# A change to a kernel

A Trainium2 kernel in Tile. Each change is traced through the code before it is run; then its result is given, and at the end why.

## The inputs

From the reference program:

~~~python
D_MODEL = 1024
BATCH = 1
SEQ = 2048
DEPTH = 1
DEC_BATCH = 1
DEC_SEQ = 64
PAST_LEN = 1024
CHUNK = 64
D_POOL = D_MODEL // 2
N_POOL_GROUPS = 4
POOL_GROUP = D_POOL // N_POOL_GROUPS
POOL_WINDOWS = (2, 4, 8, 16)
POOL_BUF = max(POOL_WINDOWS) - 1
D_LSTM = D_MODEL - D_POOL
N_HEADS = 4
HEAD_DIM = D_LSTM // N_HEADS
D_MIX = D_POOL + D_LSTM
D_IN = D_POOL + 4 * D_LSTM + 2 * N_HEADS
D_FF = 2816
CONV_W = 3
CONV_BUF = CONV_W - 1
EPS = 1e-6
kernel_name = 'hymba_pool_mlstm_convffn_stream'
_drawn_inputs = setup_inputs
def setup_inputs(seed: int = 0) -> dict:
    key = jax.random.key(seed)
    ks = jax.random.split(key, 32)
    f32 = jnp.float32
    nrm = lambda k, s, sc: jax.random.normal(k, s, f32) * sc
    b_i = nrm(ks[0], (DEPTH, N_HEADS), 0.1)
    b_f = jnp.linspace(3.0, 6.0, N_HEADS, dtype=f32)[None, :] + nrm(ks[1], (DEPTH, N_HEADS), 0.1)
    return {
        'x_prompt': nrm(ks[2], (BATCH, SEQ, D_MODEL), 1.0),
        'x_sample': nrm(ks[3], (DEC_BATCH, DEC_SEQ, D_MODEL), 1.0),
        'state_pool': nrm(ks[4], (DEPTH, DEC_BATCH, POOL_BUF, D_POOL), 1.0),
        'state_mlstm_C': nrm(ks[5], (DEPTH, DEC_BATCH, N_HEADS, HEAD_DIM, HEAD_DIM), 0.1),
        'state_mlstm_n': nrm(ks[6], (DEPTH, DEC_BATCH, N_HEADS, HEAD_DIM), 0.1),
        'state_mlstm_m': jax.random.uniform(ks[7], (DEPTH, DEC_BATCH, N_HEADS), f32, 0.0, 1.0),
        'state_conv': nrm(ks[8], (DEPTH, DEC_BATCH, CONV_BUF, 2 * D_FF), 1.0),
        'c_prompt': nrm(ks[9], (BATCH, D_MODEL), 1.0),
        'c_sample': nrm(ks[10], (DEC_BATCH, D_MODEL), 1.0),
        'w_ada': nrm(ks[11], (DEPTH, D_MODEL, 6 * D_MODEL), 0.5 * D_MODEL ** -0.5),
        'b_ada': nrm(ks[12], (DEPTH, 6 * D_MODEL), 0.01),
        'g_norm1': 1.0 + nrm(ks[13], (DEPTH, D_MODEL), 0.05),
        'w_in': nrm(ks[14], (DEPTH, D_MODEL, D_IN), D_MODEL ** -0.5),
        'b_gate': jnp.concatenate([b_i, b_f], -1),
        'w_pool': nrm(ks[15], (DEPTH, N_POOL_GROUPS, POOL_GROUP, POOL_GROUP), POOL_GROUP ** -0.5),
        's_pool': 1.0 + nrm(ks[16], (DEPTH, D_POOL), 0.05),
        'g_head': 1.0 + nrm(ks[17], (DEPTH, D_LSTM), 0.05),
        'w_out': nrm(ks[18], (DEPTH, D_MIX, D_MODEL), D_MIX ** -0.5),
        'g_norm2': 1.0 + nrm(ks[19], (DEPTH, D_MODEL), 0.05),
        'w_up': nrm(ks[20], (DEPTH, D_MODEL, 2 * D_FF), D_MODEL ** -0.5),
        'w_conv': nrm(ks[21], (DEPTH, CONV_W, 2 * D_FF), CONV_W ** -0.5),
        'b_conv': nrm(ks[22], (DEPTH, 2 * D_FF), 0.01),
        'w_down': nrm(ks[23], (DEPTH, D_FF, D_MODEL), D_FF ** -0.5),
        'g_final': 1.0 + nrm(ks[24], (D_MODEL,), 0.05),
    }
def setup_inputs(seed=0):
    import zlib
    import numpy as np
    out = dict(_drawn_inputs(seed))
    spreads = {}
    factors = {'state_pool': 3.271,
     'state_mlstm_m': 7.52,
     's_pool': 5.561,
     'g_head': 8.0,
     'b_conv': 34.177,
     'state_conv': 4.354}
    for name, (base, spread) in spreads.items():
        noise = np.random.default_rng([zlib.crc32(name.encode()), seed]).standard_normal(out[name].shape)
        drawn = base * np.exp(spread * noise) if base else spread * noise
        out[name] = __import__('jax').numpy.asarray(drawn.astype(out[name].dtype))
    for name, factor in factors.items():
        out[name] = (out[name] * factor).astype(out[name].dtype)
    return out
~~~

## The kernel

This version passes the check below.

~~~python
from contextlib import ExitStack
import numpy as np
import concourse.bass as bass
import concourse.tile as tile
from concourse import mybir
from concourse._compat import with_exitstack
F32 = mybir.dt.float32
F32R = mybir.dt.float32r
AF = mybir.ActivationFunctionType
ALU = mybir.AluOpType
PSUM = bass.MemoryType.PSUM
DRAM = bass.MemoryType.DRAM
P = 128
D = 1024
KD = D // P
TP, TS = 2048, 64
NTOK = TP + TS
GT = 512
NG = TP // GT
TMAX = GT + TS
NF = 22
PARTS = ((0, 8), (8, 16), (16, 22))
EPS = 1e-6
HD = 128
NH = 4
VC = (256, 264)
WN = 4 * 264
NEG = -1.0e30
V_G1, V_G2, V_GF, V_SP, V_GH = 0, 8, 16, 24, 28
V_BC, V_WC, V_BA, V_CP, V_SC = 32, 76, 208, 256, 272
NV = 360
C_ID, C_L127, C_L63, C_CNT = 0, 128, 256, 384
NCST = 448
@with_exitstack
def tile_layer(ctx: ExitStack, tc: tile.TileContext, xT, vecs, cst, rst, rowv, w_ada, w_qkou, w_v, w_pool,
               w_out, w_up, w_down, st_C, st_pool, yT, o_pool, o_C, o_m, o_conv):
    nc = tc.nc
    act, dve, pool, pe = nc.scalar, nc.vector, nc.gpsimd, nc.tensor
    cp = ctx.enter_context(tc.tile_pool(name="cp", bufs=1))
    wp = ctx.enter_context(tc.tile_pool(name="wp", bufs=3))
    hl = ctx.enter_context(tc.tile_pool(name="hl", bufs=2))
    sp = ctx.enter_context(tc.tile_pool(name="sp", bufs=7))
    sm = ctx.enter_context(tc.tile_pool(name="sm", bufs=2))
    pm = ctx.enter_context(tc.tile_pool(name="pm", bufs=4, space=PSUM))
    p2 = ctx.enter_context(tc.tile_pool(name="p2", bufs=4, space=PSUM))
    dr = ctx.enter_context(tc.tile_pool(name="dr", bufs=1, space=DRAM))
    def mm_ps():
        return pm.tile([P, 512], F32, tag="mm", name="mm")
    def m2_ps():
        return p2.tile([P, 512], F32, tag="m2", name="m2")
    def scr():
        return sp.tile([P, TMAX], F32, tag="scr", name="scr")
    bg = ([], [], [])
    def tick(i=0):
        q = bg[i]
        while q:
            try:
                next(q[0])
                return
            except StopIteration:
                q.pop(0)
    def drain(*which):
        for i in which or (0, 1, 2):
            while bg[i]:
                tick(i)
    V = cp.tile([P, NV], F32, tag="V", name="V")
    nc.sync.dma_start(out=V, in_=vecs)
    C = cp.tile([P, NCST], F32, tag="C", name="C")
    nc.sync.dma_start(out=C, in_=cst[:, :NCST])
    RST = cp.tile([4, TMAX], F32, tag="RST", name="RST")
    nc.sync.dma_start(out=RST, in_=rst)
    RV = cp.tile([4, 3], F32, tag="RV", name="RV")
    nc.sync.dma_start(out=RV, in_=rowv)
    ident = C[:, C_ID:C_ID + P]
    ones = cp.tile([P, P], F32, tag="ones", name="ones")
    pool.memset(ones, 1.0)
    half = cp.tile([P, 8], F32, tag="half", name="half")
    pool.memset(half, -0.5)
    ones_r = cp.tile([P, P], F32R, tag="ones_r", name="ones_r")
    dve.tensor_copy(ones_r, ones)
    ident_r = cp.tile([P, P], F32R, tag="ident_r", name="ident_r")
    dve.tensor_copy(ident_r, ident)
    MOD = cp.tile([P, 6, KD, 2], F32, tag="MOD", name="MOD")
    G1 = cp.tile([P, KD, 2], F32, tag="G1", name="G1")
    G2 = cp.tile([P, KD, 2], F32, tag="G2", name="G2")
    GH = cp.tile([P, NH], F32, tag="GH", name="GH")
    dve.tensor_scalar(out=GH, in0=V[:, V_GH:V_GH + NH], scalar1=0.5, scalar2=None, op0=ALU.mult)
    CA = cp.tile([P, KD, 2], F32, tag="CA", name="CA")
    act.activation(CA.rearrange("p k s -> p s k"),
                   V[:, V_CP:V_CP + 16].rearrange("p (s k) -> p s k", s=2), AF.Silu)
    MR = cp.tile([P, 256], F32, tag="MR", name="MR")
    pool.memset(MR, 0.0)
    def modcol(m):
        return lambda k, s: MOD[:, m, k, s:s + 1]
    sh1, gt1, sh2, gt2 = modcol(0), modcol(2), modcol(3), modcol(5)
    def ada(m):
        ps = mm_ps()
        for k in range(KD):
            raw = wp.tile([P, WN], F32, tag="raw", name="raw")
            nc.sync.dma_start(out=raw[:, :1024], in_=w_ada[m, k])
            for j in range(4):
                pe.matmul(ps[32 * j:32 * j + 2, :256], CA[:, k, :], raw[:, j * 256:(j + 1) * 256],
                          start=(k == 0), stop=(k == KD - 1))
            yield
        for j in range(4):
            if j % 2 == 0:
                act.activation(MR[32 * j:32 * j + 2, :], ps[32 * j:32 * j + 2, :256], AF.Copy)
            else:
                dve.tensor_copy(MR[32 * j:32 * j + 2, :], ps[32 * j:32 * j + 2, :256])
        yield
        pt = m2_ps()
        for n in range(2):
            pe.transpose(pt[:, n * P:(n + 1) * P], MR[:, n * P:(n + 1) * P], ident)
        dst = MOD[:, m].rearrange("p (j n) s -> p j n s", n=2)
        bia = V[:, V_BA + m * 8:V_BA + (m + 1) * 8].rearrange("p (j n) -> p j n", n=2)
        for n in range(2):
            src = pt[:, n * P:(n + 1) * P].rearrange("p (j t) -> p j t", t=32)
            dve.tensor_tensor(out=dst[:, :, n, :], in0=src[:, :, 0:2],
                              in1=bia[:, :, n].unsqueeze(2).broadcast_to([P, 4, 2]), op=ALU.add)
        if m in (1, 4):
            Gt, v0 = (G1, V_G1) if m == 1 else (G2, V_G2)
            dve.scalar_tensor_tensor(out=Gt, in0=MOD[:, m], scalar=1.0,
                                     in1=V[:, v0:v0 + 8].unsqueeze(2).broadcast_to([P, KD, 2]),
                                     op0=ALU.add, op1=ALU.mult)
        yield
    class Grp:
        pass
    groups = []
    for g in range(NG):
        o = Grp()
        o.g, o.t0 = g, g * GT
        o.last = g == NG - 1
        o.T = TMAX if o.last else GT
        o.blks = [(0, 288), (288, 576)] if o.last else [(0, GT)]
        o.segs = [(0, GT, 0)] + ([(GT, TMAX, 1)] if o.last else [])
        o.chunks = [(c * P, P, 0) for c in range(4)] + ([(GT, TS, 1)] if o.last else [])
        o.tsegs = [(0, 4, P, 0)] + ([(4, 5, TS, 1)] if o.last else [])
        o.pieces = []
        for bi, (lo, hi) in enumerate(o.blks):
            for (a, b, s) in o.segs:
                l, h = max(lo, a), min(hi, b)
                if l < h:
                    o.pieces.append((bi, l - lo, h - lo, l, h, s))
        groups.append(o)
    U_ORDER = (3, 2, 1, 0)
    stream = []
    for g in range(NG):
        stream += [(w_v[hv][kh], 4 * VC[hv]) for hv in range(2) for kh in range(2)]
        stream += [(w_qkou[b + hd], 1024) for hd in range(NH) for b in (4, 8, 12)]
        stream += [(w_qkou[gi], 1024) for gi in U_ORDER]
        stream += [(w_out[n], 1024) for n in range(KD)]
    for g in range(NG):
        for (f0, f1_) in PARTS:
            for f in range(f0, f1_):
                stream += [(w_up[f], 1024), (w_up[NF + f], 1024)]
            stream += [(w_down[n, :, f0 * P:f1_ * P], (f1_ - f0) * P) for n in range(KD)]
    ready = []
    pos = [0]
    def fetch():
        if pos[0] < len(stream):
            src, n = stream[pos[0]]
            pos[0] += 1
            raw = wp.tile([P, WN], F32, tag="raw", name="raw")
            nc.sync.dma_start(out=raw[:, :n], in_=src)
            wh = wp.tile([P, WN], F32R, tag="wh", name="wh")
            act.activation(wh[:, :n], raw[:, :n], AF.Copy)
            wl = wp.tile([P, WN], F32R, tag="wl", name="wl")
            dve.tensor_tensor(out=wl[:, :n], in0=raw[:, :n], in1=wh[:, :n].bitcast(F32), op=ALU.subtract)
            ready.append((wh, wl))
    def get_w():
        while len(ready) < 2:
            n = len(ready)
            fetch()
            if len(ready) == n:
                break
        return ready.pop(0)
    PASSES = ((0, 0), (0, 1), (1, 0))
    def gemm(ps, W, mv, o, ks=None, first=True, last=True, order=None, late=None):
        order = order or list(range(len(mv)))
        ks = ks or order
        for k in ks:
            if late is not None and k == late:
                drain(0, 2)
            for pi, (a, b) in enumerate(PASSES):
                for bi, (lo, hi) in enumerate(o.blks):
                    pe.matmul(ps[bi][:, :hi - lo], W[a][:, k * P:(k + 1) * P], mv[k][:, b, lo:hi],
                              start=(k == order[0] and pi == 0), stop=(k == order[-1] and pi == 2))
            if order.index(k) % 2 == 1:
                tick(0)
        tick(1)
        tick(2)
    def hl_tile(k):
        return hl.tile([P, 2, TMAX], F32R, tag=f"hl{k}", name=f"hl{k}")
    def split(dst, src, w):
        act.activation(dst[:, 0, :w], src, AF.Copy)
        dve.tensor_tensor(out=dst[:, 1, :w], in0=src, in1=dst[:, 0, :w].bitcast(F32), op=ALU.subtract)
    def sq_acc(ssum, src, T, first):
        if first:
            act.activation(ssum[:, :T], src, AF.Square)
        else:
            s = scr()
            act.activation(s[:, :T], src, AF.Square)
            pool.tensor_tensor(out=ssum[:, :T], in0=ssum[:, :T], in1=s[:, :T], op=ALU.add)
    def ssum_tile():
        return sp.tile([P, TMAX], F32, tag="ssum", name="ssum", bufs=1)
    def rstd_cols(ssum, o, out):
        ps = m2_ps()
        for ti, (lo, n, s) in enumerate(o.chunks):
            pe.matmul(ps[:n, ti:ti + 1], ssum[:, lo:lo + n], ones[:, 0:1], start=True, stop=True)
        for (a, b, n, s) in o.tsegs:
            dve.tensor_scalar(out=out[:n, a:b], in0=ps[:n, a:b], scalar1=1.0 / D, scalar2=EPS,
                              op0=ALU.mult, op1=ALU.add)
            pool.tensor_tensor(out=out[:n, a:b], in0=out[:n, a:b], in1=half[:n, :b - a], op=ALU.pow)
    def bcast(rs, o, box):
        rb = sp.tile([P, TMAX], F32, tag="rb", name="rb", bufs=1)
        dg = scr()
        dh = sp.tile([P, TMAX], F32R, tag="scr", name="dh")
        dl = sp.tile([P, TMAX], F32R, tag="scr", name="dl")
        for (a, b, n, s) in o.tsegs:
            lo = a * P
            w = (b - a) * n
            v = dg[:n, lo:lo + w].rearrange("p (t c) -> p t c", c=n)
            dve.tensor_tensor(out=v, in0=ident[:n, :n].unsqueeze(1).broadcast_to([n, b - a, n]),
                              in1=rs[:n, a:b].unsqueeze(2).broadcast_to([n, b - a, n]), op=ALU.mult)
            act.activation(dh[:n, lo:lo + w], dg[:n, lo:lo + w], AF.Copy)
            dve.tensor_tensor(out=dl[:n, lo:lo + w], in0=dg[:n, lo:lo + w], in1=dh[:n, lo:lo + w].bitcast(F32),
                              op=ALU.subtract)
        yield
        yield
        for (a, b, n, s) in o.tsegs:
            lo = a * P
            w = (b - a) * n
            ps = m2_ps()
            pe.matmul(ps[:, :w], ones_r[:n, :], dh[:n, lo:lo + w], start=True, stop=False)
            pe.matmul(ps[:, :w], ones_r[:n, :], dl[:n, lo:lo + w], start=False, stop=True)
            act.activation(rb[:, lo:lo + w], ps[:, :w], AF.Copy)
        box.append(rb)
        yield
    def modulate(dst, x, k, rb, G, sh, o):
        t = scr()
        for (a, b, s) in o.segs:
            dve.scalar_tensor_tensor(out=t[:, a:b], in0=x[:, a:b], scalar=G[:, k, s:s + 1], in1=rb[:, a:b],
                                     op0=ALU.mult, op1=ALU.mult)
            act.activation(dst[:, 0, a:b], t[:, a:b], AF.Identity, bias=sh(k, s))
            dve.scalar_tensor_tensor(out=dst[:, 1, a:b], in0=t[:, a:b], scalar=sh(k, s),
                                     in1=dst[:, 0, a:b].bitcast(F32), op0=ALU.add, op1=ALU.subtract)
    x2d = dr.tile([KD, P, NTOK], F32, tag="x2d", name="x2d")
    RS2 = cp.tile([P, NG, 5], F32, tag="RS2", name="RS2")
    with ExitStack() as actx:
        a1 = actx.enter_context(tc.tile_pool(name="a1", bufs=1))
        a2 = actx.enter_context(tc.tile_pool(name="a2", bufs=2))
        def load_x(k, o):
            x = scr()
            nc.sync.dma_start(out=x[:, :o.T], in_=xT[k, :, o.t0:o.t0 + o.T])
            return x
        def norm1(o, box):
            ssum = ssum_tile()
            for k in range(KD):
                x = load_x(k, o)
                sq_acc(ssum, x[:, :o.T], o.T, k == 0)
                if k % 4 == 3:
                    yield
            yield
            rs = sm.tile([P, 5], F32, tag="rs", name="rs")
            rstd_cols(ssum, o, rs)
            yield
            yield
            yield from bcast(rs, o, box)
        def norm1_apply(o, box, h):
            for k in range(KD):
                x = load_x(k, o)
                d = hl_tile(k)
                modulate(d, x, k, box[0], G1, sh1, o)
                h.append(d)
                yield
        box, h = [], []
        bg[0].append(norm1(groups[0], box))
        tick(0)
        tick(0)
        bg[1].append(ada(1))
        drain(1)
        drain(0)
        bg[1].append(ada(0))
        drain(1)
        bg[0].append(norm1_apply(groups[0], box, h))
        drain(0)
        WPO = a1.tile([P, 4, P], F32, tag="WPO", name="WPO")
        nc.sync.dma_start(out=WPO, in_=w_pool)
        mask_r = a1.tile([P, 512], F32R, tag="mask_r", name="mask_r")
        E_r = a1.tile([36, NH, P], F32R, tag="E_r", name="E_r")
        for (dst, c0, np_) in ((mask_r, 0, P), (E_r.rearrange("p h n -> p (h n)"), 512, 36)):
            t = scr()
            nc.sync.dma_start(out=t[:np_, :512], in_=cst[:np_, NCST + c0:NCST + c0 + 512])
            dve.tensor_copy(dst, t[:np_, :512])
        R4 = a1.tile([P, TMAX], F32, tag="R4", name="R4")
        pool.memset(R4, 0.0)
        RHL = a1.tile([36, TMAX], F32R, tag="RHL", name="RHL")
        pool.memset(RHL.bitcast(F32), 0.0)
        M = a1.tile([4, TMAX + 2], F32, tag="M", name="M")
        pool.memset(M[:, 0:1], 0.0)
        dve.tensor_copy(M[:, GT + 1:GT + 2], RV[:, 2:3])
        CS = a1.tile([P, 2, NH, 129], F32, tag="CS", name="CS")
        pool.memset(CS[:, 0], 0.0)
        nc.sync.dma_start(out=CS[:, 1], in_=st_C)
        UH = a1.tile([P, 2, 4, 16], F32, tag="UH", name="UH")
        pool.memset(UH[:, 0], 0.0)
        nc.sync.dma_start(out=UH[:, 1], in_=st_pool)
        PO = a1.tile([P, 2, 4, 15], F32, tag="PO", name="PO")
        def proj_v(o, h):
            nt = len(o.chunks)
            va = a1.tile([P, 5, NH, 129], F32, tag="va", name="va")
            pool.memset(va[:, :, :, 128:129], 1.0)
            gt = sm.tile([P, 5, 8], F32, tag="gt", name="gt")
            for hv in range(2):
                cols = VC[hv]
                ps = [mm_ps() if ti < 4 else m2_ps() for ti in range(nt)]
                for kh in range(2):
                    W = get_w()
                    for ti, (lo, n, s) in enumerate(o.chunks):
                        for k4 in range(4):
                            for pi, (a, b) in enumerate(PASSES):
                                pe.matmul(ps[ti][:n, :cols], h[4 * kh + k4][:, b, lo:lo + n],
                                          W[a][:, k4 * cols:(k4 + 1) * cols],
                                          start=(kh == 0 and k4 == 0 and pi == 0),
                                          stop=(kh == 1 and k4 == 3 and pi == 2))
                        tick(0)
                    tick(1)
                for ti, (lo, n, s) in enumerate(o.chunks):
                    if hv == 1:
                        dve.tensor_copy(gt[:n, ti, :], ps[ti][:n, 256:264])
                    act.activation(va[:n, ti, 2 * hv:2 * hv + 2, 0:128],
                                   ps[ti][:n, :256].rearrange("p (h v) -> p h v", v=128), AF.Copy)
            return va, gt
        def gate_rows(o, gt, cols):
            T = o.T
            ir, z = scr(), scr()
            for (a, b, n, s) in o.tsegs:
                pi_, pf_ = m2_ps(), m2_ps()
                for ti in range(a, b):
                    c0 = (ti - a) * n
                    pe.transpose(pi_[:4, c0:c0 + n], gt[:n, ti, 0:4], ident[:n, :n])
                    pe.transpose(pf_[:4, c0:c0 + n], gt[:n, ti, 4:8], ident[:n, :n])
                w = (b - a) * n
                act.activation(ir[:4, a * P:a * P + w], pi_[:4, :w], AF.Identity, bias=RV[:, 0:1])
                dve.tensor_scalar(out=z[:4, a * P:a * P + w], in0=pf_[:4, :w], scalar1=RV[:, 1:2], scalar2=None,
                                  op0=ALU.add)
            e = scr()
            dve.scalar_tensor_tensor(out=e[:4, :T], in0=z[:4, :T], scalar=-1.0, in1=z[:4, :T],
                                     op0=ALU.mult, op1=ALU.max)
            act.activation(e[:4, :T], e[:4, :T], AF.Exp, scale=-1.0)
            act.activation(e[:4, :T], e[:4, :T], AF.Ln, bias=1.0)
            lf = z
            dve.scalar_tensor_tensor(out=lf[:4, :T], in0=z[:4, :T], scalar=0.0, in1=e[:4, :T],
                                     op0=ALU.min, op1=ALU.subtract)
            b_ = scr()
            dve.tensor_tensor_scan(out=b_[:4, :T], data0=RST[:, :T], data1=lf[:4, :T], initial=0.0,
                                   op0=ALU.mult, op1=ALU.add)
            mo = [1, GT + 2]
            for (a, b, s) in o.segs:
                w = b - a
                m0 = mo[s]
                if s == 0 and o.g > 0:
                    dve.tensor_copy(M[:, 0:1], M[:, GT:GT + 1])
                dve.tensor_tensor_scan(out=M[:, m0:m0 + w], data0=lf[:4, a:b], data1=ir[:4, a:b],
                                       initial=M[:, m0 - 1:m0], op0=ALU.add, op1=ALU.max)
            cc = e
            dve.tensor_tensor(out=cc[:4, :T], in0=ir[:4, :T], in1=b_[:4, :T], op=ALU.subtract)
            act.activation(R4[0:4, :T], cc[:4, :T], AF.Copy)
            r = ir
            for (a, b, n, s) in o.tsegs:
                lo, w, m0 = a * P, (b - a) * n, mo[s]
                dve.tensor_tensor(out=r[:4, lo:lo + w], in0=b_[:4, lo:lo + w], in1=M[:, m0:m0 + w], op=ALU.subtract)
                act.activation(R4[64:68, lo:lo + w], M[:, m0:m0 + w], AF.Copy, scale=-1.0)
                def v3(ap):
                    return ap.rearrange("p (t c) -> p t c", c=n)
                mp = v3(M[:, m0 - 1:m0 - 1 + w])[:, :, 0:1].broadcast_to([4, b - a, n])
                dve.tensor_tensor(out=v3(R4[32:36, lo:lo + w]), in0=v3(r[:4, lo:lo + w]), in1=mp, op=ALU.add)
                rl = v3(r[:4, lo:lo + w])[:, :, n - 1:n].broadcast_to([4, b - a, n])
                dve.tensor_tensor(out=v3(R4[96:100, lo:lo + w]), in0=v3(cc[:4, lo:lo + w]), in1=rl, op=ALU.add)
            act.activation(RHL[0:4, :T], r[:4, :T], AF.Copy)
            dve.tensor_tensor(out=RHL[32:36, :T], in0=r[:4, :T], in1=RHL[0:4, :T].bitcast(F32), op=ALU.subtract)
            for _ in range(7):
                yield
            CL = sm.tile([P, 5, 4, 4], F32, tag="CL", name="CL")
            GL = sm.tile([P, 20], F32, tag="GL", name="GL")
            for (a, b, n, s) in o.tsegs:
                pt = m2_ps()
                for ti in range(a, b):
                    pe.transpose(pt[:n, (ti - a) * P:(ti - a + 1) * P], R4[:, ti * P:ti * P + n], ident)
                for qn in range(4):
                    src = pt[:n, :(b - a) * P].rearrange("p (t c) -> p t c", c=P)[:, :, 32 * qn:32 * qn + 4]
                    if qn == 0:
                        dve.tensor_copy(CL[:n, a:b, qn, :], src)
                    else:
                        act.activation(CL[:n, a:b, qn, :], src, AF.Exp)
            yield
            yield
            pb = m2_ps()
            for (a, b, n, s) in o.tsegs:
                sel = C[:n, (C_L127 if s == 0 else C_L63):][:, :P]
                pe.matmul(pb[:, 4 * a:4 * b], sel, CL[:n, a:b, 1, :], start=True, stop=True)
            dve.tensor_copy(GL[:, :4 * len(o.chunks)], pb[:, :4 * len(o.chunks)])
            cols += [CL, GL]
            yield
        def evac(o, ps, dst, fn, **kw):
            for bi, (lo, hi) in enumerate(o.blks):
                act.activation(dst[:, lo:hi], ps[bi][:, :hi - lo], fn, **kw)
        def proj(o, h):
            W = get_w()
            ps = [mm_ps() for _ in o.blks]
            gemm(ps, W, h, o)
            return ps
        def proj_qko(o, h):
            q = a2.tile([P, TMAX], F32, tag="q", name="q")
            evac(o, proj(o, h), q, AF.Copy)
            k = a2.tile([P, TMAX], F32, tag="k", name="k")
            evac(o, proj(o, h), k, AF.Copy, scale=HD ** -0.5)
            th = a2.tile([P, TMAX], F32, tag="th", name="th")
            evac(o, proj(o, h), th, AF.Tanh, scale=0.5)
            return q, k, th
        def lstm(o, hd, qko, va, cols, mix):
            T = o.T
            q, k, th = qko
            CL, GL = cols
            at = a2.tile([P, TMAX], F32, tag="at", name="at")
            kw = a2.tile([P, 5, P], F32, tag="kw", name="kw")
            nd = a2.tile([P, 5, 129], F32, tag="nd", name="nd")
            for (a, b, n, s) in o.tsegs:
                lo, w = a * P, (b - a) * n
                pr = m2_ps()
                pe.matmul(pr[:n, :w], E_r[:, hd, :n], RHL[:, lo:lo + w], start=True, stop=False)
                pe.matmul(pr[:n, :w], ident_r[:n, :n], mask_r[:n, :w], start=False, stop=True)
                for ti in range(a, b):
                    c0 = (ti - a) * n
                    act.activation(at[:n, ti * P:ti * P + n], pr[:n, c0:c0 + n], AF.Exp, bias=CL[:n, ti, 0, hd:hd + 1])
            yield
            for (a, b, n, s) in o.tsegs:
                lo, w = a * P, (b - a) * n
                pk = m2_ps()
                for ti in range(a, b):
                    pe.transpose(pk[:n, (ti - a) * P:(ti - a + 1) * P], k[:, ti * P:ti * P + n], ident)
                dve.tensor_tensor(out=kw[:n, a:b, :], in0=pk[:n, :(b - a) * P].rearrange("p (t c) -> p t c", c=P),
                                  in1=CL[:n, a:b, 3, hd:hd + 1].broadcast_to([n, b - a, P]), op=ALU.mult)
            yield
            for (a, b, n, s) in o.tsegs:
                lo, w = a * P, (b - a) * n
                pq = m2_ps()
                for ti in range(a, b):
                    c0 = (ti - a) * n
                    pe.matmul(pq[:n, c0:c0 + n], k[:, ti * P:ti * P + n], q[:, ti * P:ti * P + n],
                              start=True, stop=True)
                dve.tensor_tensor(out=at[:n, lo:lo + w], in0=at[:n, lo:lo + w], in1=pq[:n, :w], op=ALU.mult)
            yield
            yield
            sq = sm.tile([P, 5], F32, tag="sq", name="sq")
            for ti, (lo, n, s) in enumerate(o.chunks):
                pc = p2.tile([P, 3, 129], F32, tag="m2", name="pc")
                pe.matmul(pc[:, 2, :], kw[:n, ti, :], va[:n, ti, hd, :], start=True, stop=True)
                pe.matmul(pc[:n, 1, :], q[:, lo:lo + n], CS[:, s, hd, :], start=True, stop=True)
                pe.matmul(pc[:n, 0, :], at[:n, lo:lo + n], va[:n, ti, hd, :], start=True, stop=True)
                dve.scalar_tensor_tensor(out=CS[:, s, hd, :], in0=CS[:, s, hd, :],
                                         scalar=GL[:, ti * 4 + hd:ti * 4 + hd + 1], in1=pc[:, 2, :],
                                         op0=ALU.mult, op1=ALU.add)
                act.activation(nd[:n, ti, :], pc[:n, 0, :], AF.Copy)
                dve.scalar_tensor_tensor(out=nd[:n, ti, :], in0=pc[:n, 1, :], scalar=CL[:n, ti, 1, hd:hd + 1],
                                         in1=nd[:n, ti, :], op0=ALU.mult, op1=ALU.add)
                jk = sm.tile([P, P], F32, tag="jk", name="jk")
                act.activation(jk[:n, :], nd[:n, ti, 0:128], AF.Square, accum_out=sq[:n, ti:ti + 1])
                yield
            dd = sm.tile([P, 5], F32, tag="dd", name="dd")
            rc = sm.tile([P, 5], F32, tag="rc", name="rc")
            sf = sm.tile([P, 5], F32, tag="sf", name="sf")
            for (a, b, n, s) in o.tsegs:
                den = nd[:n, a:b, 128]
                dve.scalar_tensor_tensor(out=dd[:n, a:b], in0=den, scalar=-1.0, in1=den, op0=ALU.mult, op1=ALU.max)
                dve.tensor_tensor(out=dd[:n, a:b], in0=dd[:n, a:b], in1=CL[:n, a:b, 2, hd], op=ALU.max)
                dve.reciprocal(out=rc[:n, a:b], in_=dd[:n, a:b])
                dve.tensor_tensor(out=sf[:n, a:b], in0=rc[:n, a:b], in1=rc[:n, a:b], op=ALU.mult)
                dve.scalar_tensor_tensor(out=sf[:n, a:b], in0=sq[:n, a:b], scalar=1.0 / HD, in1=sf[:n, a:b],
                                         op0=ALU.mult, op1=ALU.mult)
                dve.tensor_scalar(out=sf[:n, a:b], in0=sf[:n, a:b], scalar1=EPS, scalar2=None, op0=ALU.add)
                pool.tensor_tensor(out=sf[:n, a:b], in0=sf[:n, a:b], in1=half[:n, :b - a], op=ALU.pow)
                dve.tensor_tensor(out=sf[:n, a:b], in0=sf[:n, a:b], in1=rc[:n, a:b], op=ALU.mult)
                hs = nd[:n, a:b, 0:128]
                dve.tensor_tensor(out=hs, in0=hs, in1=sf[:n, a:b].unsqueeze(2).broadcast_to([n, b - a, P]),
                                  op=ALU.mult)
            yield
            yield
            yield
            hp = scr()
            for (a, b, n, s) in o.tsegs:
                lo, w = a * P, (b - a) * n
                ph = m2_ps()
                for ti in range(a, b):
                    c0 = (ti - a) * n
                    pe.transpose(ph[:, c0:c0 + n], nd[:n, ti, 0:128], ident[:n, :n])
                act.activation(hp[:, lo:lo + w], ph[:, :w], AF.Copy, scale=GH[:, hd:hd + 1])
            dve.scalar_tensor_tensor(out=hp[:, :T], in0=th[:, :T], scalar=1.0, in1=hp[:, :T],
                                     op0=ALU.add, op1=ALU.mult)
            split(mix, hp[:, :T], T)
            yield
        UE = 16 + GT + 16 + TS
        def poolmix(o, gi, ps, mix):
            w = 2 << gi
            u = a1.tile([P, UE], F32, tag="u", name="u")
            s1 = a1.tile([P, UE], F32, tag="s1", name="s1")
            s2 = a1.tile([P, UE], F32, tag="s2", name="s2")
            E = UE if o.last else 16 + GT
            pool.tensor_copy(u[:, 0:16], UH[:, 0, gi, :])
            uo = (16, GT + 32)
            for (bi, pa, pb, a, b, s) in o.pieces:
                d0 = uo[s] + a - (GT if s else 0)
                act.activation(u[:, d0:d0 + b - a], ps[bi][:, pa:pb], AF.Copy)
            if o.last:
                pool.tensor_copy(u[:, 16 + GT:32 + GT], UH[:, 1, gi, :])
                pool.tensor_copy(PO[:, 0, gi, :], u[:, GT + 1:GT + 16])
                pool.tensor_copy(PO[:, 1, gi, :], u[:, UE - 15:UE])
            else:
                pool.tensor_copy(UH[:, 0, gi, :], u[:, GT:GT + 16])
            cur, sh, st = u, 1, 1
            bufs = [s1, s2]
            for i in range(gi + 1):
                nx = bufs[i % 2]
                pool.tensor_tensor(out=nx[:, st:E], in0=cur[:, st:E], in1=cur[:, st - sh:E - sh], op=ALU.add)
                cur = nx
                sh *= 2
                st += sh
            df = scr()
            for (a, b, s) in o.segs:
                d0 = uo[s]
                n = b - a
                if o.g == 0:
                    dve.tensor_tensor(out=df[:, 0:16], in0=cur[:, 16:32],
                                      in1=C[:, C_CNT + 16 * gi:C_CNT + 16 * gi + 16], op=ALU.mult)
                    dve.tensor_tensor(out=df[:, 0:16], in0=df[:, 0:16], in1=u[:, 16:32], op=ALU.subtract)
                    a, d0, n = 16, 32, n - 16
                dve.scalar_tensor_tensor(out=df[:, a:b], in0=cur[:, d0:d0 + n], scalar=1.0 / w, in1=u[:, d0:d0 + n],
                                         op0=ALU.mult, op1=ALU.subtract)
            yield
            sc = V[:, V_SP + gi:V_SP + gi + 1]
            for (lo, hi) in o.blks:
                pp = m2_ps()
                pe.matmul(pp[:, :hi - lo], WPO[:, gi, :], df[:, lo:hi], start=True, stop=True)
                act.activation(mix[:, 0, lo:hi], pp[:, :hi - lo], AF.Copy, scale=sc)
                dve.scalar_tensor_tensor(out=mix[:, 1, lo:hi], in0=pp[:, :hi - lo], scalar=sc,
                                         in1=mix[:, 0, lo:hi].bitcast(F32), op0=ALU.mult, op1=ALU.subtract)
            yield
        def stat2(o, ssum):
            yield
            yield
            rstd_cols(ssum, o, RS2[:, o.g, :])
            yield
        def outproj(o, mix):
            ssum = ssum_tile()
            for n in range(KD):
                x = load_x(n, o)
                W = get_w()
                ps = [mm_ps() for _ in o.blks]
                gemm(ps, W, mix, o, order=[4, 5, 6, 7, 3, 2, 1, 0], late=0 if n == 0 else None)
                for (bi, pa, pb, a, b, s) in o.pieces:
                    dve.scalar_tensor_tensor(out=x[:, a:b], in0=ps[bi][:, pa:pb], scalar=gt1(n, s), in1=x[:, a:b],
                                             op0=ALU.mult, op1=ALU.add)
                nc.sync.dma_start(out=x2d[n, :, o.t0:o.t0 + o.T], in_=x[:, :o.T])
                sq_acc(ssum, x[:, :o.T], o.T, n == 0)
            bg[0].append(stat2(o, ssum))
        for o in groups:
            drain(1)
            va, gt = proj_v(o, h)
            drain(0)
            if o.g < 3:
                bg[1].append(ada(2 + o.g))
            elif o.g == 3:
                pass
            cols = []
            bg[0].append(gate_rows(o, gt, cols))
            mix = [hl_tile(k) for k in range(KD)]
            box, hn = [], []
            for hd in range(NH):
                qko = proj_qko(o, h)
                if hd == 0:
                    drain(0)
                bg[0].append(lstm(o, hd, qko, va, cols, mix[4 + hd]))
                if hd == 1 and o.g == 0:
                    bg[1].append(ada(5))
                if hd == 2 and not o.last:
                    bg[1].append(norm1(groups[o.g + 1], box))
            for gi in U_ORDER:
                ps = proj(o, h)
                pg = poolmix(o, gi, ps, mix[gi])
                next(pg)
                bg[2].append(pg)
            drain(1)
            if not o.last:
                bg[1].append(norm1_apply(groups[o.g + 1], box, hn))
            outproj(o, mix)
            h = hn
        drain()
        nc.sync.dma_start(out=o_pool, in_=PO)
        nc.sync.dma_start(out=o_C, in_=CS)
        nc.sync.dma_start(out=o_m[0], in_=M[:, GT:GT + 1])
        nc.sync.dma_start(out=o_m[1], in_=M[:, TMAX + 1:TMAX + 2])
    with ExitStack() as fctx:
        f1 = fctx.enter_context(tc.tile_pool(name="f1", bufs=1))
        f2 = fctx.enter_context(tc.tile_pool(name="f2", bufs=2))
        UC = f1.tile([P, 2 * NF, 2], F32, tag="UC", name="UC")
        pool.memset(UC, 0.0)
        OC = f1.tile([P, 2, 2 * NF, 2], F32, tag="OC", name="OC")
        EX = 2 + GT + 2 + TS
        def conv(o, f, ps, tag):
            ext = f2.tile([P, EX], F32, tag="e" + tag, name="e" + tag)
            pool.tensor_copy(ext[:, 0:2], UC[:, f, :])
            uo = (2, GT + 4)
            for (bi, pa, pb, a, b, s) in o.pieces:
                d0 = uo[s] + a - (GT if s else 0)
                act.activation(ext[:, d0:d0 + b - a], ps[bi][:, pa:pb], AF.Copy)
            if o.last:
                pool.tensor_copy(ext[:, GT + 2:GT + 4], V[:, V_SC + 2 * f:V_SC + 2 * f + 2])
                pool.tensor_copy(OC[:, 0, f, :], ext[:, GT:GT + 2])
                pool.tensor_copy(OC[:, 1, f, :], ext[:, EX - 2:EX])
            else:
                pool.tensor_copy(UC[:, f, :], ext[:, GT:GT + 2])
            E = EX - 2 if o.last else GT
            t = f2.tile([P, EX], F32, tag="t" + tag, name="t" + tag)
            def wc(j):
                return V[:, V_WC + 44 * j + f:V_WC + 44 * j + f + 1]
            act.activation(t[:, :E], ext[:, 2:2 + E], AF.Identity, scale=wc(2), bias=V[:, V_BC + f:V_BC + f + 1])
            for j in (1, 0):
                dve.scalar_tensor_tensor(out=t[:, :E], in0=ext[:, j:j + E], scalar=wc(j), in1=t[:, :E],
                                         op0=ALU.mult, op1=ALU.add)
            return t
        def up(o, h, f, tag):
            W = get_w()
            ps = [mm_ps() for _ in o.blks]
            gemm(ps, W, h, o)
            return conv(o, f, ps, tag)
        def load_x2(o):
            x3 = []
            for k in range(KD):
                x = f2.tile([P, TMAX], F32, tag=f"x{k}", name=f"x{k}")
                nc.sync.dma_start(out=x[:, :o.T], in_=x2d[k, :, o.t0:o.t0 + o.T])
                x3.append(x)
            return x3
        def norm2_apply(o, x3, box, h):
            for k in range(KD):
                d = hl_tile(k)
                modulate(d, x3[k], k, box[0], G2, sh2, o)
                h.append(d)
                yield
        def final(o, x3, ssum):
            T = o.T
            yield
            rs = sm.tile([P, 5], F32, tag="rs", name="rs")
            rstd_cols(ssum, o, rs)
            yield
            yield
            box = []
            yield from bcast(rs, o, box)
            rb = box[0]
            for k in range(KD):
                dve.scalar_tensor_tensor(out=x3[k][:, :T], in0=x3[k][:, :T], scalar=V[:, V_GF + k:V_GF + k + 1],
                                         in1=rb[:, :T], op0=ALU.mult, op1=ALU.mult)
                nc.sync.dma_start(out=yT[k, :, o.t0:o.t0 + T], in_=x3[k][:, :T])
                if k % 2:
                    yield
        x3 = load_x2(groups[0])
        box, h = [], []
        bg[0].append(bcast(RS2[:, 0, :], groups[0], box))
        drain()
        bg[0].append(norm2_apply(groups[0], x3, box, h))
        drain()
        for o in groups:
            T = o.T
            for pi, (f0, f1_) in enumerate(PARTS):
                nf = f1_ - f0
                lastp = pi == len(PARTS) - 1
                av = []
                if lastp and not o.last:
                    drain(0)
                    x3n = load_x2(groups[o.g + 1])
                    box, hn = [], []
                    bg[0].append(bcast(RS2[:, o.g + 1, :], groups[o.g + 1], box))
                for f in range(f0, f1_):
                    ta = up(o, h, f, "a")
                    tg = up(o, h, NF + f, "g")
                    E = EX - 2 if o.last else GT
                    act.activation(tg[:, :E], tg[:, :E], AF.Silu)
                    pr = scr()
                    pool.tensor_tensor(out=pr[:, :GT], in0=ta[:, :GT], in1=tg[:, :GT], op=ALU.mult)
                    if o.last:
                        pool.tensor_tensor(out=pr[:, GT:T], in0=ta[:, GT + 2:E], in1=tg[:, GT + 2:E], op=ALU.mult)
                    d = hl_tile(f - f0)
                    split(d, pr[:, :T], T)
                    av.append(d)
                if lastp and not o.last:
                    drain(0)
                    bg[1].append(norm2_apply(groups[o.g + 1], x3n, box, hn))
                if lastp:
                    ssum = ssum_tile()
                def down_evac(n, ps):
                    for (bi, pa, pb, a, b, s) in o.pieces:
                        dve.scalar_tensor_tensor(out=x3[n][:, a:b], in0=ps[bi][:, pa:pb], scalar=gt2(n, s),
                                                 in1=x3[n][:, a:b], op0=ALU.mult, op1=ALU.add)
                    if lastp:
                        sq_acc(ssum, x3[n][:, :T], T, n == 0)
                order = list(range(nf))
                Ws = [get_w(), get_w()]
                pss = [[m2_ps() for _ in o.blks] for _ in Ws]
                for W, ps in zip(Ws, pss):
                    gemm(ps, W, av, o, ks=order[:-1], order=order)
                for n, (W, ps) in enumerate(zip(Ws, pss)):
                    gemm(ps, W, av, o, ks=order[-1:], order=order)
                    down_evac(n, ps)
                for n in range(2, KD):
                    W = get_w()
                    ps = [m2_ps() for _ in o.blks]
                    gemm(ps, W, av, o)
                    down_evac(n, ps)
            drain()
            bg[0].append(final(o, x3, ssum))
            if not o.last:
                x3, h = x3n, hn
        drain()
        nc.sync.dma_start(out=o_conv, in_=OC)
def _constants():
    c = np.zeros((P, NCST + 1024), np.float32)
    c[:, C_ID:C_ID + P] = np.eye(P)
    c[127, C_L127:C_L127 + P] = 1.0
    c[63, C_L63:C_L63 + P] = 1.0
    for g in range(4):
        cnt = np.minimum(2 << g, np.arange(16) + 1).astype(np.float32)
        c[:, C_CNT + 16 * g:C_CNT + 16 * g + 16] = np.float32(1.0) / cnt
    s = np.arange(P)
    m = np.where(s[:, None] > s[None, :], NEG, 0.0)
    c[:, NCST:NCST + 512] = np.tile(m, (1, 4))
    for h in range(NH):
        c[h, NCST + 512 + h * P:NCST + 512 + (h + 1) * P] = 1.0
        c[32 + h, NCST + 512 + h * P:NCST + 512 + (h + 1) * P] = 1.0
    return c
def kernel(**inputs):
    import concourse.bacc as _bacc
    import concourse.tile as _tile
    from concourse.bass_utils import run_bass_kernel_spmd as _run
    i = {k: np.asarray(v) for k, v in inputs.items()}
    def col(a):
        return a.reshape(-1, P).T
    def blocks(w, nk):
        nb = w.shape[1] // P
        return np.ascontiguousarray(w.reshape(nk, P, nb, P).transpose(2, 1, 0, 3)).reshape(nb, P, nk * P)
    w_in = i["w_in"][0]
    v_cols = [w_in[:, 1536:1792], np.concatenate([w_in[:, 1792:2048], w_in[:, 2560:2568]], 1)]
    sc = i["state_conv"][0, 0].reshape(2, 44, P).transpose(2, 1, 0).reshape(P, 88)
    arrays = {
        "xT": np.concatenate([i["x_prompt"][0], i["x_sample"][0]], 0).T.reshape(KD, P, NTOK),
        "vecs": np.concatenate([
            col(i["g_norm1"][0]), col(i["g_norm2"][0]), col(i["g_final"]), col(i["s_pool"][0]), col(i["g_head"][0]),
            col(i["b_conv"][0]), col(i["w_conv"][0]), col(i["b_ada"][0]), col(i["c_prompt"][0]),
            col(i["c_sample"][0]), sc], 1),
        "cst": _constants(),
        "rst": np.tile((np.arange(TMAX) % P != 0).astype(np.float32), (4, 1)),
        "rowv": np.stack([i["b_gate"][0, :4], i["b_gate"][0, 4:], i["state_mlstm_m"][0, 0]], 1),
        "w_ada": i["w_ada"][0].reshape(KD, P, 6, 1024).transpose(2, 0, 1, 3),
        "w_qkou": blocks(np.concatenate([w_in[:, :1536], w_in[:, 2048:2560]], 1), KD),
        "w_v0": v_cols[0].reshape(2, 4, P, 256).transpose(0, 2, 1, 3).reshape(2, P, 1024),
        "w_v1": v_cols[1].reshape(2, 4, P, 264).transpose(0, 2, 1, 3).reshape(2, P, 1056),
        "w_pool": i["w_pool"][0].transpose(1, 0, 2),
        "w_out": blocks(i["w_out"][0], KD),
        "w_up": blocks(i["w_up"][0], KD),
        "w_down": blocks(i["w_down"][0], NF),
        "st_C": np.concatenate([i["state_mlstm_C"][0, 0].transpose(2, 0, 1),
                                i["state_mlstm_n"][0, 0].T[:, :, None]], 2),
        "st_pool": np.pad(i["state_pool"][0, 0].T.reshape(4, P, 15).transpose(1, 0, 2), ((0, 0), (0, 0), (1, 0))),
    }
    arrays = {k: np.ascontiguousarray(v) for k, v in arrays.items()}
    outs = {"yT": (KD, P, NTOK), "o_pool": (P, 2, 4, 15), "o_C": (P, 2, NH, 129), "o_m": (2, NH, 1),
            "o_conv": (P, 2, 2 * NF, 2)}
    nc = _bacc.Bacc("TRN2", target_bir_lowering=False, num_devices=1)
    a = {k: nc.dram_tensor(k, v.shape, mybir.dt.from_np(v.dtype), kind="ExternalInput").ap() for k, v in arrays.items()}
    w_v = (a.pop("w_v0"), a.pop("w_v1"))
    b = {k: nc.dram_tensor(k, s, F32, kind="ExternalOutput").ap() for k, s in outs.items()}
    with _tile.TileContext(nc) as tc:
        tile_layer(tc, w_v=w_v, **a, **b)
    r = _run(nc, [arrays], core_ids=[0]).results[0]
    y = r["yT"].reshape(D, NTOK).T
    res = [np.ascontiguousarray(y[:TP])[None], np.ascontiguousarray(y[TP:])[None]]
    for s in range(2):
        Cn = r["o_C"][:, s]
        res += [
            np.ascontiguousarray(r["o_pool"][:, s].transpose(2, 1, 0).reshape(15, 512))[None, None],
            np.ascontiguousarray(Cn[:, :, :128].transpose(1, 2, 0))[None, None],
            np.ascontiguousarray(Cn[:, :, 128].T)[None, None],
            np.ascontiguousarray(r["o_m"][s, :, 0])[None, None],
            np.ascontiguousarray(r["o_conv"][:, s].transpose(2, 1, 0).reshape(2, 5632))[None, None],
        ]
    return tuple(res)
~~~

## The check

Each version is built for the chip and then run in the instruction-level simulator with its race detector on. The run must end, and the outputs must be finite and agree with the reference within bounds. A version can fail by a data race, a semaphore race, a deadlock, NaN or inf, wrong values, a read of memory that it has not written, or a refusal by the build. The simulator fills memory that was never written with NaN and refuses most reads of bytes that still belong to an earlier tile. Tile gives a tile its slot at its first write; tiles of one tag take their slots in the order in which the code first writes them, while other ready work may be reordered; a deadlock over slots is found when the kernel is built.

## Change 1, to the kernel above

~~~diff
--- before.py
+++ after.py
@@ -50,7 +50,7 @@
         return p2.tile([P, 512], F32, tag="m2", name="m2")
     def scr():
         return sp.tile([P, TMAX], F32, tag="scr", name="scr")
-    bg = ([], [], [])
+    bg = ([], [], [], [])
     def tick(i=0):
         q = bg[i]
         while q:
@@ -60,7 +60,7 @@
             except StopIteration:
                 q.pop(0)
     def drain(*which):
-        for i in which or (0, 1, 2):
+        for i in which or (0, 1, 2, 3):
             while bg[i]:
                 tick(i)
     V = cp.tile([P, NV], F32, tag="V", name="V")
@@ -93,11 +93,14 @@
     def modcol(m):
         return lambda k, s: MOD[:, m, k, s:s + 1]
     sh1, gt1, sh2, gt2 = modcol(0), modcol(2), modcol(3), modcol(5)
-    def ada(m):
+    def ada(m, bufs=None):
         ps = mm_ps()
         for k in range(KD):
-            raw = wp.tile([P, WN], F32, tag="raw", name="raw")
-            nc.sync.dma_start(out=raw[:, :1024], in_=w_ada[m, k])
+            if bufs is None:
+                raw = wp.tile([P, WN], F32, tag="raw", name="raw")
+                nc.sync.dma_start(out=raw[:, :1024], in_=w_ada[m, k])
+            else:
+                raw = bufs[k]
             for j in range(4):
                 pe.matmul(ps[32 * j:32 * j + 2, :256], CA[:, k, :], raw[:, j * 256:(j + 1) * 256],
                           start=(k == 0), stop=(k == KD - 1))
@@ -185,10 +188,10 @@
                 for bi, (lo, hi) in enumerate(o.blks):
                     pe.matmul(ps[bi][:, :hi - lo], W[a][:, k * P:(k + 1) * P], mv[k][:, b, lo:hi],
                               start=(k == order[0] and pi == 0), stop=(k == order[-1] and pi == 2))
-            if order.index(k) % 2 == 1:
+            if order.index(k) in (1, 2, 4, 6, 7):
                 tick(0)
-        tick(1)
-        tick(2)
+        for i in (1, 2, 3):
+            tick(i)
     def hl_tile(k):
         return hl.tile([P, 2, TMAX], F32R, tag=f"hl{k}", name=f"hl{k}")
     def split(dst, src, w):
@@ -273,17 +276,40 @@
                 modulate(d, x, k, box[0], G1, sh1, o)
                 h.append(d)
                 yield
+        def big(k):
+            return hl_tile(k).bitcast(F32).rearrange("p a t -> p (a t)")
+        o0 = groups[0]
+        x0, c1, c0 = [], [], []
+        for k in range(KD):
+            x0.append(big(k))
+            nc.sync.dma_start(out=x0[k][:, :GT], in_=xT[k, :, 0:GT])
+        for k in range(KD):
+            c1.append(big(k))
+            nc.sync.dma_start(out=c1[k][:, :1024], in_=w_ada[1, k])
+        ssum = ssum_tile()
+        for k in range(KD):
+            sq_acc(ssum, x0[k][:, :GT], GT, k == 0)
+        rs = sm.tile([P, 5], F32, tag="rs", name="rs")
+        rstd_cols(ssum, o0, rs)
+        for _ in ada(1, c1):
+            pass
+        for k in range(KD):
+            c0.append(big(k))
+            nc.sync.dma_start(out=c0[k][:, :1024], in_=w_ada[0, k])
         box, h = [], []
-        bg[0].append(norm1(groups[0], box))
-        tick(0)
-        tick(0)
-        bg[1].append(ada(1))
-        drain(1)
-        drain(0)
-        bg[1].append(ada(0))
-        drain(1)
-        bg[0].append(norm1_apply(groups[0], box, h))
-        drain(0)
+        for _ in bcast(rs, o0, box):
+            pass
+        for k in range(KD):
+            dve.tensor_tensor(out=x0[k][:, :GT], in0=x0[k][:, :GT], in1=box[0][:, :GT], op=ALU.mult)
+        for _ in ada(0, c0):
+            pass
+        for k in range(KD):
+            d = hl_tile(k)
+            act.activation(d[:, 0, :GT], x0[k][:, :GT], AF.Identity, scale=G1[:, k, 0:1], bias=sh1(k, 0))
+            dve.tensor_scalar(out=x0[k][:, :GT], in0=x0[k][:, :GT], scalar1=G1[:, k, 0:1], scalar2=sh1(k, 0),
+                              op0=ALU.mult, op1=ALU.add)
+            dve.tensor_tensor(out=d[:, 1, :GT], in0=x0[k][:, :GT], in1=d[:, 0, :GT].bitcast(F32), op=ALU.subtract)
+            h.append(d)
         WPO = a1.tile([P, 4, P], F32, tag="WPO", name="WPO")
         nc.sync.dma_start(out=WPO, in_=w_pool)
         mask_r = a1.tile([P, 512], F32R, tag="mask_r", name="mask_r")
@@ -452,6 +478,7 @@
                 dve.tensor_tensor(out=at[:n, lo:lo + w], in0=at[:n, lo:lo + w], in1=pq[:n, :w], op=ALU.mult)
             yield
             yield
+            yield
             sq = sm.tile([P, 5], F32, tag="sq", name="sq")
             for ti, (lo, n, s) in enumerate(o.chunks):
                 pc = p2.tile([P, 3, 129], F32, tag="m2", name="pc")
@@ -484,8 +511,8 @@
                 hs = nd[:n, a:b, 0:128]
                 dve.tensor_tensor(out=hs, in0=hs, in1=sf[:n, a:b].unsqueeze(2).broadcast_to([n, b - a, P]),
                                   op=ALU.mult)
-            yield
-            yield
+            for _ in range(4 - len(o.segs)):
+                yield
             yield
             hp = scr()
             for (a, b, n, s) in o.tsegs:
@@ -525,6 +552,7 @@
                 cur = nx
                 sh *= 2
                 st += sh
+            yield
             df = scr()
             for (a, b, s) in o.segs:
                 d0 = uo[s]
@@ -568,7 +596,7 @@
             va, gt = proj_v(o, h)
             drain(0)
             if o.g < 3:
-                bg[1].append(ada(2 + o.g))
+                bg[3].append(ada(2 + o.g))
             elif o.g == 3:
                 pass
             cols = []
@@ -581,8 +609,8 @@
                     drain(0)
                 bg[0].append(lstm(o, hd, qko, va, cols, mix[4 + hd]))
                 if hd == 1 and o.g == 0:
-                    bg[1].append(ada(5))
-                if hd == 2 and not o.last:
+                    bg[3].append(ada(5))
+                if hd == 0 and not o.last:
                     bg[1].append(norm1(groups[o.g + 1], box))
             for gi in U_ORDER:
                 ps = proj(o, h)
~~~

### Trace

1. The hunks, in order.
 - `bg` gets a fourth queue, and a bare `drain()` covers it.
 - `ada(m, bufs=None)` can take preloaded weights.
 - `gemm` calls `tick(0)` at order indices 1, 2, 4, 6, 7, then `tick` of 1, 2, 3 once each.
 - The start of phase A is rewritten: `big(k)` views of `hl{k}` tiles hold x (`x0`) and the ada weights (`c1`, `c0`); `h` is made inline.
 - `lstm` gets one more `yield` after the q·k product, and its later yields become `4 - len(o.segs)` plus one.
 - `poolmix` gets a `yield` between the window sums and `df = scr()`.
 - `ada(2 + o.g)` and `ada(5)` move to queue 3; `norm1` of the next group moves from `hd == 2` to `hd == 0`.

2. Slots at startup. `hl` has `bufs=2` per tag, and the tiles of `hl{k}` are, in order, x0, c1, c0, d. x0 and c1 fill the two slots. c0 needs one back while x0 lives until the last `dve.tensor_tensor`. Does that lock? c1's last reader is `ada(1, c1)`, traced before c0's DMA, and slots come from a free pool, so c0 takes c1's slot. d takes c0's after `ada(0, c0)`. No cycle follows.

3. Startup shapes and operands. An hl tile is 2 × 576 = 1152 words per partition; the ada load uses 1024 and x uses 512. `bitcast(F32)` gives fp32 to `pe.matmul` beside the fp32 `CA`. In `ada` the k index meets `bufs[k]`, loaded from `w_ada[m, k]`. G1 is written by ada(1), and `sh1` by ada(0), before the inline modulate. The value is x·rb·G1 + sh1 in both halves: `d[:, 0]` by the activation, `d[:, 1]` as the difference. Only `:GT` is written, and group 0 has T = 512. This closes.

4. Queue 0 budget. For a one-segment group, `lstm` yields after `at`, after `kw`, three times after `pq`, four times for chunks, four times before `hp`, and once at the end: 14. The write of `mix` precedes the 14th. One head gives three gemms of 5 ticks, 15 in all, so heads 0 to 2 finish before the next is appended. Head 3 has the four U gemms, 20 ticks. In the last group the count is 5 + 5 + 3 + 1 = 14, the same. So mix[4..7] are written before outproj, which reads them first.

5. `norm1` moved earlier. It uses `ssum` and `rb`, each one slot. The earlier `ssum` is last read in `stat2`, emptied by `drain(0)` after `proj_v`; the earlier `rb` is last read in `norm1_apply`, emptied by `drain(1)` at the top of the group loop. Both come before `hd == 0`, so this holds. The `ada` calls in queue 3 fill `gt1` by ada(2), which must end before group 0's outproj: its eleven steps see 12 qko gemms and 4 U gemms, with ada(5) queued behind. Enough.

6. `poolmix` and queue 2. A generator now stops at Y1 (sums done), Y2 (`df` done) and Y3 (`mix` written). `tick` advances only `q[0]`, and each gemm calls `tick(2)` once. Name the generators A (gi 3), B (gi 2), C (gi 1), D (gi 0). Queue 2 is empty at the start of the U loop.
 - proj of A, then `next(A)`: Y1; A appended.
 - proj of B: tick takes A to Y2. `next(B)`: Y1.
 - proj of C: tick takes A to Y3, so `mix[3]` is written. `next(C)`: Y1.
 - proj of D: tick meets A's end, pops it, takes B to Y2. `next(D)`: Y1.
 Here B has its `df` but no `mix[2]`; C and D have neither `df` nor mix.

7. Does something finish B and C before the reader? After the loop come `drain(1)`, an append to queue 1, and `outproj`. Its first gemm has `order=[4, 5, 6, 7, 3, 2, 1, 0], late=0`. The drain of queue 2 is `if late is not None and k == late: drain(0, 2)`, which fires only at k = 0, the eighth step. Inside the k loop only `tick(0)` is called; `tick(2)` comes after the loop. So the steps k = 2 and k = 1 issue `pe.matmul(... mv[k][:, b, lo:hi] ...)` on `mix[2]` and `mix[1]` while the instructions that write those tiles have not been traced.

8. Check against the old counts. Formerly `next(pg)` ran through `df`, so A wrote `mix[3]` in B's gemm, B wrote `mix[2]` in C's gemm, and C wrote `mix[1]` in D's gemm; only D was left, and `late=0` covered it. The added `yield` costs each generator one tick more, with no gemm added. The old slack was exactly zero, so two generators are now late.

9. What the machine then has. Tile records dependencies in trace order, so the k = 2 read has no producer; B's later write of `mix[2]` is a write after that read. `mix[2]` is a fresh `hl2` tile with no slot, since a tile gets one at its first write. The read is therefore of unwritten bytes, or of bytes of an earlier `hl2` tile. It happens in group 0, on every schedule.

10. The single-buffered `u`, `s1`, `s2` (`a1`, `bufs=1`). `next(C)` writes a new `u` before B's `df`, which reads B's `u`, is traced? B's `df` is traced in D's gemm, after C's sums. C's first write must wait for B's release, and so for a later-traced DVE instruction. B's `df` needs only B's tiles and a `scr` slot, and no `scr` tile between them depends on C's `u`, so reordering ready work resolves it. The same holds for D behind C. A slot cycle is not shown, though this remains a secondary risk.

11. Weighing. Startup, `lstm` counts, `ssum`, `rb` and the ada order hold. The certain fault is the read of `mix[2]` and then `mix[1]` in the first outproj before their writers exist. A refusal by the scheduler over the slot order of `u` is possible but not established. The forecast is a read of memory that was never written.

Verdict before the run: it reads memory that it has not written, or goes out of bounds (chance of passing: 4 in 100).

### Result

The version read memory that it had not written, or went out of bounds.

~~~text
RuntimeError: Attempt to read data for sbuf tensor hl2_597 (id: 96) accessed memory that's potentially conflicting with
  - hl2_115 (line 196, id: 23)
~~~

## Trying a fix

Steps 6 to 9 found this. `hl2_597` is the `hl2` tile being read, which fits the unwritten `mix[2]` of step 9; `hl2_115`, id 23, line 196, is the other tile on those bytes. Each U gemm after the first needs a second queue 2 tick, before the next `u` is written.

~~~diff
--- before.py
+++ after.py
@@ -615,4 +615,5 @@
             for gi in U_ORDER:
                 ps = proj(o, h)
+                tick(2)
                 pg = poolmix(o, gi, ps, mix[gi])
                 next(pg)
~~~

Each U gemm and its extra `tick(2)` take the previous generator through `df` and its `mix` write, so mix[3], mix[2] and mix[1] are written before `outproj`; `late=0` still covers mix[0]. Each `df` is again traced before the next `u`, which removes the slot risk of step 10. The new `yield` still separates sums from `df`. What remains is a fault in later groups that this one hid. Chance of passing: 80 in 100.

The patched version passed the check.

The pass confirms that the second `tick(2)` brings `mix[2]` and `mix[1]` ahead of their readers, and that nothing hidden behind them fails the check; the patched version was not run on a chip. The patch cures the fault. In the patched version no gemm stands between a `df` and its small matmul. Another place to mend is `late`: at 2 it would drain before k = 2.

## Why change 1 failed

The deciding rule, from the stated check, is that the simulator refuses most reads of bytes that still belong to an earlier tile. A dependency follows the order in which the code traces instructions, so a writer traced after its reader does not feed it.

Before the change, one stop fewer per `poolmix` left only D unfinished, and `late=0` covered it.

A chip would be harmed (not run): by the code, the matmul would multiply stale bytes into the output.

The trace in hindsight. The forecast was right. Steps 6 and 7 decided it, and their recount agrees: three generators are unfinished after D's projection, two more than `late=0` covers. The 14 `lstm` steps against 15 ticks per head also agree.

One count is off. Step 5 gives `ada` eleven steps, but it stops at ten yields (eight in the k loop, one after the copies to `MR`, one at the end), and `tick` spends no step on its end. Ten still fit within the 16 gemms, so that conclusion stands.

Step 9 left "unwritten bytes, or of bytes of an earlier `hl2` tile" open. The message settles the second, so "never written" in step 11 is the less exact wording.

Step 10's doubt about the single-buffered `u` is answered by the message, which is the simulator's refusal of a read. A deadlock over slots is found when the kernel is built, and the failing version got past the build. In the failing version `next(C)` writes a new `u` before B's `df` is traced. In the patched version B's `df` comes first, and C's comes before `next(D)`. The order of the failing version therefore caused no deadlock over slots, and the patch was not needed for that.

To carry over. When a `yield` is added to a generator that is stepped once per gemm from a shared queue, recount the steps each queued generator gets before its first reader, and check that the forced drain precedes the first read of every tile still unwritten, in the order in which the reader uses them.
